# A change to a kernel

A Trainium2 kernel in raw Bass. Each change is traced through the code before it is run; then its result is given, and at the end why.

## The inputs

From the reference program:

~~~python
D_MODEL = 1024
BATCH = 1
SEQ = 256
DEPTH = 1
N_MIXERS = 2
D_RNN = 1280
LRU_BLOCKS = 16
LRU_BLOCK_W = D_RNN // LRU_BLOCKS
CONV_W = 4
LRU_C = 8.0
N_HEADS = 16
N_KV_HEADS = 4
HEAD_DIM = 64
GROUP = N_HEADS // N_KV_HEADS
WINDOW = 128
ATT_BLOCK = WINDOW
Q_DIM = N_HEADS * HEAD_DIM
KV_DIM = N_KV_HEADS * HEAD_DIM
QKV_DIM = Q_DIM + 2 * KV_DIM
N_GROUPS = 4
EXPERTS_PER_GROUP = 8
N_EXPERTS = N_GROUPS * EXPERTS_PER_GROUP
TOP_K = 2
D_EXPERT = 512
MOE_BLOCK = 128
ALPHA = (2 * DEPTH) ** 0.25
BETA = (8 * DEPTH) ** -0.25
LN_EPS = 1e-5
N_REC_LAYERS = (DEPTH + N_MIXERS - 1) // N_MIXERS
N_ATT_LAYERS = DEPTH // N_MIXERS
DEPTH_2 = 2
ALPHA_2 = (2 * DEPTH_2) ** 0.25
BETA_2 = (8 * DEPTH_2) ** -0.25
N_A = (DEPTH_2 + 1) // 2
N_B = DEPTH_2 // 2
D_FF = 2816
ML_HEADS = 4
ML_DQK = D_MODEL // (2 * ML_HEADS)
ML_DV = D_MODEL // ML_HEADS
ML_QK = ML_HEADS * ML_DQK
ML_PROJ = 2 * ML_QK + 2 * D_MODEL + 4 * ML_HEADS
CHUNK = 64
N_Q_HEADS = D_MODEL // HEAD_DIM
BLOCK = 128
def setup_inputs(seed=0):
    out = dict(first_inputs(seed))
    for name, value in second_inputs(seed + 1).items():
        if name != "x":
            out[name + "_2"] = value
    return out
def setup_inputs(seed=0):
    import zlib
    import numpy as np
    out = dict(_drawn_inputs(seed))
    spreads = {}
    factors = {'rec_conv_b': 2.821,
     'rec_b_r': 34.006,
     'rec_b_i': 26.102,
     'moe_b_group': 4.853,
     'moe_b_expert': 4.93,
     'ml_norm_g_2': 26.488,
     'at_sink_2': 31.648}
    for name, (base, spread) in spreads.items():
        noise = np.random.default_rng([zlib.crc32(name.encode()), seed]).standard_normal(out[name].shape)
        drawn = base * np.exp(spread * noise) if base else spread * noise
        out[name] = __import__('jax').numpy.asarray(drawn.astype(out[name].dtype))
    for name, factor in factors.items():
        out[name] = (out[name] * factor).astype(out[name].dtype)
    return out
~~~

## The kernel

This version passes the check below. Parts that the changes do not touch are left out, as marked.

~~~python
from contextlib import ExitStack
import numpy as np
import concourse.bass as bass
from concourse import mybir
F32 = mybir.dt.float32
F32R = mybir.dt.float32r
I32 = mybir.dt.int32
ALU = mybir.AluOpType
ACT = mybir.ActivationFunctionType
AX_X = mybir.AxisListType.X
P = 128
T = 256
TT = T // P
D = 1024
KT = D // P
HALF = 512
D_RNN, BW, CONV = 1280, 80, 4
CH = D_RNN // P
GROUPS = CH // 2
PERIOD = int(np.lcm(BW, P)) // P
def gate_tiles():
    tiles, col = [], 0
    for c in range(PERIOD):
        lo, hi, row = c * P, c * P + P, [(c, 0, P)]
        if lo % BW:
            row.append((c - 1, 0, -(-(BW - lo % BW) // 32) * 32))
        if hi % BW:
            first = (P - hi % BW) // 32 * 32
            row.append((c + 1, first, P - first))
        tiles.append([])
        for a, first, rows in row:
            tiles[c].append((a, first, rows, col))
            col += rows
    return tiles, col
GATE_TILES, GATE_COLS = gate_tiles()
ALPHA = 2.0 ** 0.25
EPS = 1e-5
NG, EPG, NE = 4, 8, 32
C = 64
SLOTS = 2 * T
BLOCKS = T // C
ALPHA_2 = 4.0 ** 0.25
FF, FSTEP = 2816, 256
NSTEP = FF // FSTEP
MLH, DQK, DV = 4, 128, 256
NH, HD, NKV = 16, 64, 4
WINDOW = 128
NEG = -1e30
UNIT = 2048
RING = 12
N_LN = 8
WARM = (0, 8)
SPLIT_NORMS = (1, 3, 4, 6)
NORM_AFTER = (2, 4, 5, 7)
class Own:
    def __init__(self, eng, sem):
        self.eng, self.sem, self.n = eng, sem, 0
    def did(self, ins):
        ins.then_inc(self.sem, 1)
        self.n += 1
        return self.n
    def then(self, ins):
        self.eng.wait_ge(self.sem, self.did(ins))
def build(nc, A, out):
    ctx = ExitStack()
    with ctx:
        def sb(name, shape, dt=F32):
            return ctx.enter_context(nc.sbuf_tensor(name, shape, dt))
        def sem(name):
            return ctx.enter_context(nc.semaphore(name))
        ring = sb("ring", [P, RING, UNIT])
        arena_at = nc.sbuf_base
        arena = sb("arena", [P, 6 * UNIT])
        split = [[nc.alloc_sbuf_tensor_at(f"split_{kind}_{part}", [P, UNIT], F32R,
                                          offset=arena_at + (2 * j + i) * UNIT * 4)
                  for i, part in enumerate(("hi", "lo"))] for j, kind in enumerate("gud")]
        x_tok = sb("x_tok", [P, TT, D])
        xT = sb("xT", [P, KT, T])
        parts_at = nc.sbuf_base
        x_parts = sb("x_parts", [P, 2 * KT * T])
        x_hi, x_lo = [nc.alloc_sbuf_tensor_at(f"x_{part}", [P, KT, T], F32R, offset=parts_at + i * KT * T * 4)
                      for i, part in enumerate(("hi", "lo"))]
        h_hi = sb("h_hi", [P, 2, 2, T], F32R)
        h_lo = sb("h_lo", [P, 2, 2, T], F32R)
        work = sb("work", [P, 4 * T])
        silu = work[:, 0:2 * T].rearrange("p (a t) -> p a t", a=2)
        h_raw = work[:, 2 * T:].rearrange("p (a t) -> p a t", a=2)
        gb_row = sb("gb_row", [P, 2, D])
        ident = sb("ident", [P, P])
        upper = sb("upper", [P, P])
        lower = sb("lower", [P, P])
        strict = sb("strict", [P, P])
        ones = sb("ones", [P, P])
        misc_raw = sb("misc_raw", [8 * CH, P])
        misc = sb("misc", [P, 8 * CH])
        ng_raw = sb("ng_raw", [KT, P])
        ngT = sb("ngT", [P, KT])
        stats = sb("stats", [P, 2, 2, 6])
        mean_var = sb("mean_var", [P, 2, 2])
        rstd = sb("rstd", [P, 2])
        var_eps = sb("var_eps", [P, 2])
        neg_half = sb("neg_half", [P, 8])
        bank = [ctx.enter_context(nc.psum_tensor(f"bank{i}", [P, HALF], F32)) for i in range(8)]
        landed = [sem(f"landed{i}") for i in range(RING)]
        s_x, s_misc, s_gbrow, s_out = sem("s_x"), sem("s_misc"), sem("s_gbrow"), sem("s_out")
        consts, own_dve, own_pool = sem("consts"), sem("own_dve"), sem("own_pool")
        unit = lambda n: ring[:, n % RING, :]
        rec_w_in = A["rec_w_in"][0].rearrange("(k p) n -> p k n", p=P)
# ... lines 109 to 112 left out
        UR = 3 * GROUPS
        UA = 2 * RING
        UM = 6 * NE
        def unit_view(n, k):
            return unit(n).rearrange("p (k n) -> p k n", k=k)
        recA_used = sem("recA_used")
        block = ctx.enter_context(nc.Block())
        G = {}
        for name in ("ln_in", "ln_var", "ln_rstd", "ln_half", "ln_tr", "ln_evac", "ln_lo"):
            G[name] = sem(name)
        r = {n: sem("rec_" + n) for n in ("gelu", "x_sb", "conv", "ri_mm", "tanh", "sqrt",
                                          "t", "y", "const", "q")}
        buf = lambda a: [arena[:, a + g * 512:a + g * 512 + 512].rearrange("p (b t) -> p b t", b=2)
# ... lines 126 to 130 left out
        lam_q = sb("lam_q", [P, 12, CH])
        mo = {n: sem("moe_" + n) for n in (
            "logit", "e1", "e2", "exp1", "exp2", "assign", "rank", "pos", "gath", "gath_ev", "start", "xe",
            "ha", "hb", "silu", "h", "tr", "hT", "y", "ysb", "h0", "diag", "rows", "rows_sb", "sel", "comb")}
        xs = arena[:, 0:KT * 768].rearrange("p (k s) -> p k s", k=KT)
        onehot = arena[:, 6144:7168].rearrange("p (t s) -> p t s", t=TT)
# ... lines 137 to 145 left out
        RT = work
# ... lines 147 to 150 left out
        def rt(a, *shape):
            n = int(np.prod(shape))
            v = RT[:, a:a + n]
            if len(shape) == 2:
                return v.rearrange("p (a b) -> p a b", b=shape[1])
            if len(shape) == 3:
                return v.rearrange("p (a b c) -> p a b c", b=shape[1], c=shape[2])
            return v
# ... lines 159 to 180 left out
        def sync_program(sp):
# ... lines 182 to 213 left out
            def first_free(slot):
                if slot >= UR - RING:
                    sp.wait_ge(recA_used, slot + 1)
                    sp.sem_inc(landed[slot], 16)
                elif slot < UR - RING - 1:
                    sp.wait_ge(recA_used, RING + slot + 1)
                else:
                    sp.wait_ge(G["ln_in"], 2 * TT)
# ... lines 222 to 225 left out
                    def free(j, p=p):
                        if j < 4:
                            sp.wait_ge(mo["ha"] if j < 2 else mo["hb"], 2 * it + p - 1)
                        else:
                            sp.wait_ge(mo["y"], 2 * it + p - 1)
                    expert_loads(2 * it + p, p, free)
            sp.wait_ge(mo["start"], 1)
            over = sp.value_load(start_i[0:1, NE:NE + 1])
            with sp.If(over > C):
                overflow_loads(sp)
            later_loads(sp)
            rows = out[0].rearrange("(t p) d -> t p d", p=P)
            for t in range(TT):
                for hf in range(2):
                    h = slice(hf * HALF, (hf + 1) * HALF)
                    sp.wait_ge(G["ln_half"], 4 * (N_LN - 1) + 2 * t + hf + 1)
                    sp.dma_start(rows[t][:, h], x_tok[:, t, h]).then_inc(s_out, 16)
            sp.wait_ge(s_out, 64)
        in2 = [A["ffn_w_in_2"][l, i].rearrange("(k p) n -> p k n", p=P) for l in range(2) for i in range(2)]
        out2 = [A["ffn_w_out_2"][l, i].rearrange("(k p) d -> p k d", p=P) for l in range(2) for i in range(2)]
        ml_in = A["ml_w_in_2"][0].rearrange("(k p) n -> p k n", p=P)
        ml_out = A["ml_w_out_2"][0].rearrange("(k p) d -> p k d", p=P)
        at_in = A["at_w_in_2"][0].rearrange("(k p) n -> p k n", p=P)
        at_out = A["at_w_out_2"][0].rearrange("(k p) d -> p k d", p=P)
        f_lo = [sem(f"ffn_lo_{k}") for k in "gud"]
        f_hi = [sem(f"ffn_hi_{k}") for k in "gud"]
        f_mm = [sem(f"ffn_mm_{k}") for k in "gud"]
        f_silu, f_h, f_hhi, f_hlo = sem("ffn_silu"), sem("ffn_h"), sem("ffn_hhi"), sem("ffn_hlo")
        mx_tr, mx_act, mx_dve = sem("mix_turned"), sem("mix_act"), sem("mix_dve")
        ml = {n: sem("ml_" + n) for n in ("gp", "af", "l", "logf", "cum", "diag", "q", "k", "v", "o", "qs", "ks", "vs",
                                          "os", "b", "mask", "s", "nm", "exp", "p", "tr", "pt", "h", "h3", "ve", "rs",
                                          "y", "param", "exp0")}
        at = {n: sem("at_" + n) for n in ("k", "v", "q", "ka", "kd", "vd", "qa", "qd", "s", "nm", "p", "tr", "pt", "o",
                                          "ds", "sum", "oe", "iota")}
        FIRST = UA + UM
        units = []
        at_unit = {}
        def add_ffn(f):
            at_unit["f", f] = FIRST + len(units)
            order = [(0, 0), (1, 0)]
            for s_ in range(NSTEP - 1):
                order += [(0, s_ + 1), (1, s_ + 1), (2, s_)]
            order += [(2, NSTEP - 1)]
            for kind, s_ in order:
                at_unit["f", f, kind, s_] = FIRST + len(units)
                if kind < 2:
                    src, k = in2[f][:, :, kind * FF + s_ * FSTEP:kind * FF + (s_ + 1) * FSTEP], KT
                else:
                    src, k = out2[f][:, 2 * s_:2 * s_ + 2, :], 2
                units.append((k, src, (f_lo[kind], NSTEP * f + s_ + 1)))
        def add_columns(name, w, c, used, n):
            for j in range(2):
                at_unit[name, n + j] = FIRST + len(units)
                units.append((4, w[:, 4 * j:4 * j + 4, c * 512:(c + 1) * 512], used))
            return n + 2
        def add_rows(name, w, n, L):
            for j in range(4):
                at_unit[name, n + j] = FIRST + len(units)
                units.append((2, w[:, 2 * j:2 * j + 2, :], (G["ln_in"], 4 * L + 4)))
        add_ffn(0)
        n_ = 0
        for c_, used_ in enumerate(((ml["q"], 2), (ml["k"], 2), (ml["v"], 2), (ml["v"], 4), (ml["o"], 2), (ml["o"], 4))):
            n_ = add_columns("ml", ml_in, c_, used_, n_)
        add_rows("ml", ml_out, n_, 3)
# ... lines 290 to 296 left out
        def unit_used(n):
            if n < FIRST:
                e, j = (n - UA) // 6, (n - UA) % 6
                return (mo["ha"] if j < 2 else mo["hb"] if j < 4 else mo["y"]), e + 1
            return units[n - FIRST][2]
        def later_loads(sp):
            for n in range(FIRST, FIRST + len(units)):
                k, src, _ = units[n - FIRST]
                sp.wait_ge(*unit_used(n - RING))
                sp.dma_start(unit_view(n, k), src).then_inc(landed[n % RING], 16)
        def here(eng, n):
            eng.wait_ge(landed[n % RING], 16 * (n // RING + 1))
        ov = {n: sem("ov_" + n) for n in ("load", "xe", "h", "silu", "hm", "tr", "hT", "y", "ysb", "sel", "comb")}
        def each_overflow(eng):
            with eng.Fori(1, BLOCKS) as b:
                with eng.Fori(0, NE) as e:
                    yield (b - 1) * NE + e, b, e
        def overflow_loads(sp):
            sp.wait_ge(mo["y"], NE)
            for n, b, e in each_overflow(sp):
                sp.wait_ge(ov["y"], n + 1)
                for j in range(6):
                    w = (w1, w3)[j % 2] if j < 4 else w2
                    k0, kn = (4 * (j // 2), 4) if j < 4 else (2 * (j - 4), 2)
                    src = w[bass.ds(e, 1), :, k0:k0 + kn, :].rearrange("e p k f -> (e p) k f")
                    sp.dma_start(unit_view(j, kn), src).then_inc(ov["load"], 16)
        def pool_program(pool):
# ... lines 324 to 336 left out
            nc.gpsimd.iota(iota_s[:], pattern=[[1, SLOTS]], base=0, channel_multiplier=0,
                           allow_small_or_imprecise_dtypes=True).then_inc(consts, 1)
            for j in range(2):
                pool.wait_ge(consts, 6 + j)
                nc.gpsimd.iota(slot_p[64 * j:64 * j + 64, :], pattern=[[0, 1]], base=0, channel_multiplier=1,
                               allow_small_or_imprecise_dtypes=True).then_inc(consts, 1)
            pool.wait_ge(consts, 8)
            nc.gpsimd.iota(i_8m, pattern=[[1, EPG]], base=-64, channel_multiplier=0,
                           allow_small_or_imprecise_dtypes=True).then_inc(consts, 1)
            pool.dma_start(misc_raw[0:CONV * CH, :], A["rec_conv_w"][0].rearrange("k (n p) -> (k n) p", p=P)).then_inc(s_misc, 16)
            for j, name in enumerate(("rec_conv_b", "rec_b_r", "rec_b_i", "rec_lambda")):
# ... lines 348 to 366 left out
        def norm_pool(pool, L):
            g_src, b_src, s = (A["ln_g"], A["ln_b"], L) if L < 2 else (A["ln_g_2"], A["ln_b_2"], L - 2)
            gs = g_src.rearrange("l s d -> (l s) d")[s:s + 1, :]
            bs = b_src.rearrange("l s d -> (l s) d")[s:s + 1, :]
            if L > 0:
                pool.wait_ge(G["ln_half"], 4 * L)
            pool.dma_start(gb_row[:, 0, :], gs.broadcast_to((P, D))).then_inc(s_gbrow, 16)
            pool.dma_start(gb_row[:, 1, :], bs.broadcast_to((P, D))).then_inc(s_gbrow, 16)
            for t in range(TT):
                pool.wait_ge(G["ln_var"], 2 * L + t + 1)
                nc.gpsimd.tensor_tensor(rstd[:, t:t + 1], var_eps[:, t:t + 1], neg_half[:, 0:1], ALU.pow) \
                    .then_inc(G["ln_rstd"], 1)
        def norm_dve(dve, own, L, alpha):
            def residual(t, hf):
                dve.wait_ge(G["ln_in"], 4 * L + 2 * t + hf + 1)
                v = x_tok[:, t, hf * HALF:(hf + 1) * HALF]
                own.then(nc.vector.scalar_tensor_tensor(out=v, in0=v, scalar=alpha, in1=bank[2 * t + hf][:],
                                                        op0=ALU.mult, op1=ALU.add))
                own.did(nc.vector.bn_stats(stats[:, t, hf, :], v))
            def moments(t):
                dve.wait_ge(own_dve, own.n)
                own.then(nc.vector.bn_aggr(mean_var[:, t, :], stats[:, t, :, :].rearrange("p a b -> p (a b)")))
                nc.vector.tensor_scalar(var_eps[:, t:t + 1], mean_var[:, t, 1:2], EPS, None, ALU.add).then_inc(G["ln_var"], 1)
            def centred(t, hf):
                h = slice(hf * HALF, (hf + 1) * HALF)
                own.did(nc.vector.scalar_tensor_tensor(out=x_tok[:, t, h], in0=x_tok[:, t, h], scalar=mean_var[:, t, 0:1],
                                                       in1=gb_row[:, 0, h], op0=ALU.subtract, op1=ALU.mult))
            def scaled(t, hf):
                h = slice(hf * HALF, (hf + 1) * HALF)
                dve.wait_ge(own_dve, own.n)
                dve.wait_ge(G["ln_rstd"], 2 * L + t + 1)
                nc.vector.scalar_tensor_tensor(out=x_tok[:, t, h], in0=x_tok[:, t, h], scalar=rstd[:, t:t + 1],
                                               in1=gb_row[:, 1, h], op0=ALU.mult, op1=ALU.add).then_inc(G["ln_half"], 1)
# ... lines 400 to 422 left out
        def turned(t, b):
            return bank[4 + 2 * t + b][:].rearrange("p (k j) -> p k j", k=4)
        def norm_evac_act(act, L):
            to = x_hi if L in SPLIT_NORMS else xT
            for t in range(TT):
                for b in range(2):
                    act.wait_ge(G["ln_tr"], 4 * L + 2 * t + b + 1)
                    nc.scalar.activation(to[:, 4 * b:4 * b + 4, t * P:(t + 1) * P], turned(t, b), ACT.Copy).then_inc(G["ln_evac"], 1)
        def keep_warm(pe, n):
            for i in range(n):
                nc.tensor.matmul(bank[7][:, 0:P], ident[:], ident[:], start=True, stop=True)
        def norm_pe(pe, L):
            for t in range(TT):
                keep_warm(pe, WARM[t])
                for k in range(KT):
                    if k % 4 == 0:
                        pe.wait_ge(G["ln_half"], 4 * L + 2 * t + k // 4 + 1)
                    i = nc.tensor.transpose(bank[4 + 2 * t + k // 4][:, (k % 4) * P:(k % 4 + 1) * P],
                                            x_tok[:, t, k * P:(k + 1) * P], ident[:])
                    if k % 4 == 3:
                        i.then_inc(G["ln_tr"], 1)
        def xT_ready(pe, L):
            pe.wait_ge(G["ln_evac"], 4 * (L + 1))
# ... lines 446 to 457 left out
        GATE_PIECES = 2 * len(pieces)
        def columns(n, o):
            for b in range(2):
                for k in range(KT):
                    i = nc.tensor.matmul(o[:, b * T:(b + 1) * T], unit_view(n, KT)[:, k, b * P:(b + 1) * P],
                                         xT[:, k, :], start=(k == 0), stop=(k == KT - 1))
            i.then_inc(recA_used, 1)
# ... lines 465 to 530 left out
        def rec_act(act):
            for b in (0, 2):
                act.wait_ge(s_xT0, b + 1)
                nc.scalar.activation(xT[:, 2 * b:2 * b + 2, :], bank[b][:].rearrange("p (a t) -> p a t", a=2), ACT.Copy).then_inc(s_xT0b, 1)
            for g in range(GROUPS):
                act.wait_ge(recA_used, g + 1)
# ... lines 537 to 540 left out
            for g in range(GROUPS + 2):
                if g < GROUPS:
# ... lines 543 to 547 left out
                    nc.scalar.activation(xp[g % 2][:, :, CONV - 1:], bank[(GROUPS + g) % 2][:].rearrange("p (b t) -> p b t", b=2),
                                         ACT.Copy).then_inc(r["x_sb"], 1)
                if g >= 2:
                    q = g - 2
# ... lines 552 to 636 left out
        def moe_pe(pe):
# ... lines 638 to 650 left out
            nc.tensor.matmul(bank[2][:, 0:NE], ones[:], A12[:, 0, :], start=True, stop=False)
            nc.tensor.matmul(bank[2][:, 0:NE], ones[:], A12[:, 1, :], start=False, stop=True).then_inc(mo["rank"], 1)
            pe.wait_ge(mo["pos"], 1)
            for k in range(KT):
# ... lines 655 to 666 left out
            def hidden(e, p, count):
                pe.wait_ge(mo["xe"], e + 1)
                for k in range(KT):
                    for j in range(2):
                        n = 6 * p + 2 * (k // 4) + j
                        if k % 4 == 0:
                            pe.wait_ge(landed[n], count)
                        i = nc.tensor.matmul(bank[4 + p][64 * j:64 * j + 64, :], xe[p][:, k, :], unit_view(n, 4)[:, k % 4, :],
                                             start=(k == 0), stop=(k == KT - 1))
                    if k % 4 == 3:
                        i.then_inc(mo["ha"] if k < 4 else mo["hb"], 1)
            def down(e, p, count):
                pe.wait_ge(mo["hT"], e + 1)
                for k in range(4):
                    n = 6 * p + 4 + k // 2
                    if k % 2 == 0:
                        pe.wait_ge(landed[n], count)
                    for j in range(2):
                        i = nc.tensor.matmul(bank[6][64 * j:64 * j + 64, :], hT_e[p][:, k, :],
                                             unit_view(n, 2)[:, k % 2, j * HALF:(j + 1) * HALF], start=(k == 0), stop=(k == 3))
                i.then_inc(mo["y"], 1)
            def turn(e, p):
                pe.wait_ge(mo["h"], e + 1)
                for k in range(4):
                    i = nc.tensor.transpose(bank[7][:, k * P:(k + 1) * P], h_e[:, k * P:(k + 1) * P], ident[:])
                i.then_inc(mo["tr"], 1)
            def combine(e, p, first=False, last=False):
                pe.wait_ge(mo["ysb"], e + 1)
                pe.wait_ge(mo["sel"], e + 1)
                for t in range(TT):
                    for j in range(2):
                        i = nc.tensor.matmul(bank[2 * t + j][:], pick_e[p][64 * j:64 * j + 64, t * P:(t + 1) * P],
                                             y_e[p][64 * j:64 * j + 64, :], start=first, stop=last, skip_group_check=True)
                        if last:
                            i.then_inc(G["ln_in"], 1)
                if not last:
                    i.then_inc(mo["comb"], 1)
# ... lines 704 to 751 left out
        def moe_dve(dve, own):
# ... lines 753 to 764 left out
            def first_max(dst, values, vmax, n):
                for t in range(TT):
                    own.did(nc.vector.scalar_tensor_tensor(out=dst[:, t, :], in0=values[:, t, :], scalar=vmax[:, t:t + 1],
                                                           in1=i_8m[:, 0:n], op0=ALU.is_ge, op1=ALU.mult))
                dve.wait_ge(own_dve, own.n)
                th(nc.vector.tensor_reduce(v_m, dst, AX_X, ALU.min))
                for t in range(TT):
                    own.did(nc.vector.tensor_scalar(dst[:, t, :], dst[:, t, :], v_m[:, t:t + 1], None, ALU.is_equal))
                dve.wait_ge(own_dve, own.n)
# ... lines 774 to 843 left out
            def select(e, p):
                at_e = place[:, 0, e:e + 1] if isinstance(e, int) else place[:, 0, bass.ds(e, 1)]
                nc.vector.scalar_tensor_tensor(out=pick_e[p], in0=rows_b[:, 0, :], scalar=at_e, in1=rows_b[:, 2, :],
                                               op0=ALU.is_equal, op1=ALU.mult).then_inc(own_sel, 1)
                nc.vector.scalar_tensor_tensor(out=sel_tmp, in0=rows_b[:, 1, :], scalar=at_e, in1=rows_b[:, 3, :],
                                               op0=ALU.is_equal, op1=ALU.mult).then_inc(own_sel, 1)
            def select_sum(p, s):
                nc.vector.tensor_tensor(pick_e[p], pick_e[p], sel_tmp, ALU.add).then_inc(s, 1)
            def expert(e, p, first=False):
                if not first:
                    dve.wait_ge(mo["comb"], e - 1)
                select(e, p)
                dve.wait_ge(own_sel, 2 * e + 2)
                select_sum(p, mo["sel"])
                dve.wait_ge(mo["silu"], e + 1)
                nc.vector.tensor_tensor(h_e[64:128, :], sil_e[64:128, :], bank[4 + p][64:128, :], ALU.mult).then_inc(mo["h"], 1)
                dve.wait_ge(mo["tr"], e + 1)
                nc.vector.tensor_copy(hT_e[p], bank[7][:].rearrange("p (k c) -> p k c", k=4)[:, :, C:]).then_inc(mo["hT"], 1)
# ... lines 862 to 867 left out
            with dve.If(over > C):
                dve.wait_ge(mo["comb"], NE - 1)
                for n, b, e in each_overflow(dve):
# ... lines 871 to 877 left out
                    select_sum(0, ov["sel"])
                    dve.wait_ge(ov["silu"], n + 1)
                    nc.vector.tensor_tensor(h_e[64:128, :], sil_e[64:128, :], bank[4][64:128, :], ALU.mult).then_inc(ov["hm"], 1)
                    dve.wait_ge(ov["tr"], n + 1)
                    nc.vector.tensor_copy(hT_e[0], bank[7][:].rearrange("p (k c) -> p k c", k=4)[:, :, C:]).then_inc(ov["hT"], 1)
            ffn_first_dve(dve, 0)
        def moe_act(act):
# ... lines 885 to 888 left out
            for k in range(0, KT, 2):
                act.wait_ge(mo["gath"], k + 1)
                nc.scalar.activation(xs[:, k, 0:SLOTS], bank[k][:], ACT.Copy).then_inc(mo["gath_ev"], 1)
            def gate(e, p):
                act.wait_ge(mo["hb"], e + 1)
                nc.scalar.activation(sil_e[64:128, :], bank[4 + p][0:64, :], ACT.Silu).then_inc(mo["silu"], 1)
            def keep(e, p, first=False):
                act.wait_ge(mo["y"], e + 1)
                if not first:
                    act.wait_ge(mo["comb"], e - 1)
                nc.scalar.activation(y_e[p], bank[6][:], ACT.Copy).then_inc(mo["ysb"], 1)
            gate(0, 0)
            gate(1, 1)
            keep(0, 0, True)
            gate(2, 0)
            keep(1, 1, True)
            gate(3, 1)
            keep(2, 0)
# ... lines 907 to 912 left out
            with act.If(over > C):
                act.wait_ge(mo["comb"], NE - 1)
                for n, b, e in each_overflow(act):
                    act.wait_ge(ov["h"], n + 2)
                    nc.scalar.activation(sil_e[64:128, :], bank[4][0:64, :], ACT.Silu).then_inc(ov["silu"], 1)
                    act.wait_ge(ov["y"], n + 2)
                    act.wait_ge(ov["comb"], n + 1)
                    nc.scalar.activation(y_e[0], bank[6][:], ACT.Copy).then_inc(ov["ysb"], 1)
        def moe_pool(pool, own):
            pool.wait_ge(mo["start"], 1)
            pool.wait_ge(mo["gath_ev"], KT)
            def pick(e, p):
                at = pool.value_load(start_i[0:1, bass.ds(e, 1)] if not isinstance(e, int) else start_i[0:1, e:e + 1],
                                     min_val=0, max_val=SLOTS)
                nc.gpsimd.tensor_copy(xe[p], xs[:, :, bass.ds(at, C)]).then_inc(mo["xe"], 1)
            pick(0, 0)
            pick(1, 1)
            with pool.Fori(1, NE // 2) as it:
                for p in range(2):
                    pool.wait_ge(mo["hb"], 2 * it + p - 1)
                    pick(2 * it + p, p)
            over = pool.value_load(start_i[0:1, NE:NE + 1])
            with pool.If(over > C):
                pool.wait_ge(mo["hb"], NE)
                for n, b, e in each_overflow(pool):
                    pool.wait_ge(ov["h"], n + 1)
                    at = pool.value_load(start_i[0:1, bass.ds(e, 1)], min_val=0, max_val=SLOTS)
                    nc.gpsimd.tensor_copy(xe[0], xs[:, :, bass.ds(at + C * b, C)]).then_inc(ov["xe"], 1)
        pairs = ((0, 0), (0, 1), (1, 0))
        xp_ = (x_hi, x_lo)
        hp_ = (h_hi, h_lo)
        def slots(f):
            return (split[1], split[0], split[2]) if f == 2 else (split[0], split[1], split[2])
        def place_of(f, kind, s_):
            return slots(f)[0 if kind == 2 and s_ == NSTEP - 1 else kind]
        def up_bank(kind, s_):
            return bank[kind if s_ == 0 else 4 + 2 * (s_ % 2) + kind]
        def slot_free(act, f, kind, s_):
            if kind == 2 and s_ == NSTEP - 1:
                act.wait_ge(f_mm[0], NSTEP * (f + 1))
            elif kind == 2 and s_ > 0:
                act.wait_ge(f_mm[2], (NSTEP - 2) * f + s_)
            elif s_ > 0:
                act.wait_ge(f_mm[kind], NSTEP * f + s_)
            elif f > 0 and kind > 0:
                act.wait_ge(G["ln_in"], 4 * (NORM_AFTER[f - 1] + 1))
            elif f > 0:
                act.wait_ge(f_mm[1], NSTEP * f)
        def split_act(act, f, kind, s_):
            n = at_unit["f", f, kind, s_]
            here(act, n)
            slot_free(act, f, kind, s_)
            nc.scalar.activation(place_of(f, kind, s_)[0][:], unit(n), ACT.Copy).then_inc(f_hi[kind], 1)
        def split_dve(dve, f, kind, s_):
            n = at_unit["f", f, kind, s_]
            dve.wait_ge(f_hi[kind], NSTEP * f + s_ + 1)
            hi, lo = place_of(f, kind, s_)
            nc.vector.tensor_tensor(lo[:], unit(n), hi[:].bitcast(F32), ALU.subtract) \
                .then_inc(f_lo[kind], 1)
        def ffn_first_act(act, f):
            split_act(act, f, 0, 0)
        def ffn_first_dve(dve, f):
            split_dve(dve, f, 0, 0)
        def ffn_act(act, f):
            split_act(act, f, 1, 0)
            for s_ in range(NSTEP):
                c = NSTEP * f + s_
                act.wait_ge(f_mm[0], c + 1)
                if c:
                    act.wait_ge(f_h, c)
                nc.scalar.activation(silu, up_bank(0, s_)[:].rearrange("p (a t) -> p a t", a=2),
                                     ACT.Silu).then_inc(f_silu, 1)
                split_act(act, f, *((0, s_ + 1) if s_ < NSTEP - 1 else (2, s_)))
                act.wait_ge(f_h, c + 1)
                nc.scalar.activation(h_hi[:, s_ % 2], h_raw, ACT.Copy).then_inc(f_hhi, 1)
                if s_ < NSTEP - 1:
                    split_act(act, f, 1, s_ + 1)
                    split_act(act, f, 2, s_)
        def ffn_dve(dve, f):
            split_dve(dve, f, 1, 0)
            for s_ in range(NSTEP):
                c = NSTEP * f + s_
                split_dve(dve, f, *((0, s_ + 1) if s_ < NSTEP - 1 else (2, s_)))
                dve.wait_ge(f_silu, c + 1)
                dve.wait_ge(f_mm[1], c + 1)
                if c:
                    dve.wait_ge(f_hhi, c)
                    dve.wait_ge(f_hlo, c)
                nc.vector.scalar_tensor_tensor(out=h_raw, in0=silu, scalar=0.5,
                                               in1=up_bank(1, s_)[:].rearrange("p (a t) -> p a t", a=2),
                                               op0=ALU.mult, op1=ALU.mult).then_inc(f_h, 1)
                dve.wait_ge(f_hhi, c + 1)
                nc.vector.tensor_tensor(h_lo[:, s_ % 2], h_raw, h_hi[:, s_ % 2].bitcast(F32), ALU.subtract).then_inc(f_hlo, 1)
                if s_ < NSTEP - 1:
                    split_dve(dve, f, 1, s_ + 1)
                    split_dve(dve, f, 2, s_)
        def ffn_pe(pe, f, L):
            n_split = SPLIT_NORMS.index(L)
            def up_first():
                pe.wait_ge(f_lo[0], NSTEP * f + 1)
                w_hi, w_lo = place_of(f, 0, 0)
                for low in range(2):
                    for m in range(2):
                        for k in range(KT):
                            if m == 0 and k % 4 == 0:
                                if low:
                                    pe.wait_ge(G["ln_lo"], 4 * n_split + 2 * (k // 4) + 2)
                                else:
                                    pe.wait_ge(G["ln_evac"], 4 * L + 3 + k // 4)
                            at = slice(k * FSTEP + m * P, k * FSTEP + (m + 1) * P)
                            for w, x in ((w_hi, x_lo),) if low else ((w_hi, x_hi), (w_lo, x_hi)):
                                i = nc.tensor.matmul(up_bank(0, 0)[:, m * T:(m + 1) * T], w[:, at], x[:, k, :],
                                                     start=(not low and m == 0 and k == 0 and w is w_hi),
                                                     stop=(low == 1 and k == KT - 1), skip_group_check=True)
                i.then_inc(f_mm[0], 1)
            def up(kind, s_, c):
                pe.wait_ge(f_lo[kind], c + 1)
                for m in range(2):
                    for k in range(KT):
                        for j, (a, b) in enumerate(pairs):
                            w = place_of(f, kind, s_)[a][:, k * FSTEP + m * P:k * FSTEP + (m + 1) * P]
                            i = nc.tensor.matmul(up_bank(kind, s_)[:, m * T:(m + 1) * T], w, xp_[b][:, k, :],
                                                 start=(k == 0 and j == 0), stop=(k == KT - 1 and j == 2))
                i.then_inc(f_mm[kind], 1)
            def down(s_, c, first=False):
                weights = place_of(f, 2, s_)
                pe.wait_ge(f_hlo, c + 1)
                pe.wait_ge(f_lo[2], c + 1)
                for t in range(TT):
                    for k in range(2):
                        for j, (a, b) in enumerate(pairs):
                            for hf in range(2):
                                w = weights[b][:, k * D + hf * HALF:k * D + (hf + 1) * HALF]
                                i = nc.tensor.matmul(bank[2 * t + hf][:], hp_[a][:, s_ % 2, k, t * P:(t + 1) * P], w,
                                                     start=(first and k == 0 and j == 0), stop=False)
                i.then_inc(f_mm[2], 1)
            def down_last():
                for t in range(TT):
                    for hf in range(2):
                        for s_ in (NSTEP - 2, NSTEP - 1):
                            weights = place_of(f, 2, s_)
                            if t == 0 and hf == 0:
                                pe.wait_ge(f_hlo, NSTEP * f + s_ + 1)
                                pe.wait_ge(f_lo[2], NSTEP * f + s_ + 1)
                            for k in range(2):
                                for j, (a, b) in enumerate(pairs):
                                    w = weights[b][:, k * D + hf * HALF:k * D + (hf + 1) * HALF]
                                    i = nc.tensor.matmul(bank[2 * t + hf][:], hp_[a][:, s_ % 2, k, t * P:(t + 1) * P], w,
                                                         start=False, stop=(s_ == NSTEP - 1 and k == 1 and j == 2))
                        i.then_inc(G["ln_in"], 1)
            base = NSTEP * f
# ... lines 1064 to 1084 left out
        MS = sb("ml_small", [P, 192])
# ... lines 1086 to 1097 left out
        def ms(a, *shape):
            n = int(np.prod(shape))
            v = MS[:, a:a + n]
            return v.rearrange("p (a b) -> p a b", b=shape[1]) if len(shape) == 2 else \
                v.rearrange("p (a b c) -> p a b c", b=shape[1], c=shape[2]) if len(shape) == 3 else v
        gp = MS[:, 0:32].rearrange("p (t d w h) -> p t d w h", t=TT, d=2, w=2)
# ... lines 1104 to 1113 left out
        AS = sb("at_small", [P, 192])
# ... lines 1115 to 1120 left out
        ML_U = lambda n: at_unit["ml", n]
# ... lines 1122 to 1129 left out
            def heads(u0, banks, s):
                for j in range(2):
                    here(pe, ML_U(u0 + j))
                for h in range(MLH):
                    for k in range(KT):
                        w = unit_view(ML_U(u0 + k // 4), 4)[:, k % 4, h * P:(h + 1) * P]
                        i = nc.tensor.matmul(bank[banks[h // 2]][:, (h % 2) * T:(h % 2) * T + T], w, xT[:, k, :],
                                             start=(k == 0), stop=(k == KT - 1))
                    if h % 2:
                        i.then_inc(s, 1)
            def rows(u0, banks, s, free):
                for hf in range(2):
                    for j in range(2):
                        here(pe, ML_U(u0 + 2 * hf + j))
                    for t in range(TT):
                        if free and free[2 * hf + t]:
                            pe.wait_ge(*free[2 * hf + t])
                        for k in range(KT):
                            w = unit_view(ML_U(u0 + 2 * hf + k // 4), 4)[:, k % 4, :]
                            i = nc.tensor.matmul(bank[banks[2 * hf + t]][:], xT[:, k, t * P:(t + 1) * P], w,
                                                 start=(k == 0), stop=(k == KT - 1))
                        i.then_inc(s, 1)
# ... lines 1152 to 1174 left out
            def scores(h):
                for t in range(TT):
                    i = nc.tensor.matmul(bank[2 + h % 2][:, t * T:(t + 1) * T], q_T[:, h, t * P:(t + 1) * P], k_T[:, h, :],
                                         start=True, stop=True)
                i.then_inc(ml["s"], 1)
# ... lines 1180 to 1219 left out
        def ml_act(act):
# ... lines 1221 to 1224 left out
            for j in range(2):
                act.wait_ge(ml["q"], j + 1)
                nc.scalar.activation(q_T[:, 2 * j:2 * j + 2, :], bank[1 + j][:].rearrange("p (a t) -> p a t", a=2),
                                     ACT.Copy).then_inc(ml["qs"], 1)
            for j in range(4):
                hf, t = j // 2, j % 2
                act.wait_ge(ml["o"], j + 1)
                nc.scalar.activation(o_t[:, t, hf * HALF:(hf + 1) * HALF], bank[2 + j][:], ACT.Tanh, scale=0.5).then_inc(ml["os"], 1)
            def exps(h):
                act.wait_ge(ml["nm"], h + 1)
                for t in range(TT):
                    for d in range(2):
                        nc.scalar.activation(Wb[h % 2][:, t, d, :], Wb[h % 2][:, t, d, :], ACT.Exp,
                                             bias=n_m[h % 2][:, t, d:d + 1])
                nc.scalar.activation(floor[h % 2], floor[h % 2], ACT.Exp).then_inc(ml["exp"], 1)
            exps(0)
            exps(1)
            for h in range(MLH):
                act.wait_ge(ml["tr"], h + 1)
                nc.scalar.activation(p_T[h % 2], bank[4][:].rearrange("p (s j) -> p s j", s=TT), ACT.Copy).then_inc(ml["pt"], 1)
                if h + 2 < MLH:
                    exps(h + 2)
# ... lines 1247 to 1357 left out
        def ml_pool(pool, own):
            own.did(nc.gpsimd.memset(mask, 0.0))
            pool.wait_ge(own_pool, own.n)
            nc.gpsimd.affine_select(out=mask[:, 0, :], in_=mask[:, 0, :], compare_op=ALU.is_ge, fill=NEG, base=P,
                                    pattern=[[-1, 3 * P]], channel_multiplier=1).then_inc(ml["mask"], 1)
            nc.gpsimd.affine_select(out=mask[:, 1, :], in_=mask[:, 1, :], compare_op=ALU.is_ge, fill=NEG, base=-P,
                                    pattern=[[1, 3 * P]], channel_multiplier=-1).then_inc(ml["mask"], 1)
            for h in range(MLH):
                pool.wait_ge(ml["ve"], h + 1)
                nc.gpsimd.tensor_tensor(rs4, ve4, neg_half[:, 0:TT], ALU.pow).then_inc(ml["rs"], 1)
# ... lines 1368 to 1370 left out
        NSB = 3
# ... lines 1372 to 1377 left out
        AT_U = lambda n: at_unit["at", n]
# ... lines 1379 to 1405 left out
            def scores(h):
                if h == 0:
                    pe.wait_ge(at["ka"], 1)
                    pe.wait_ge(at["kd"], 1)
                c, r0, g = h // 2, (h % 2) * HD, h // 4
                pe.wait_ge(at["qa"] if c // 2 % 2 == 0 else at["qd"], c // 4 + 1)
                for t in range(TT):
                    i = nc.tensor.matmul(bank[h % 2][:, t * T:(t + 1) * T], qa_T[r0:r0 + HD, c, t * P:(t + 1) * P],
                                         ka_T[r0:r0 + HD, g, :], start=True, stop=True)
                i.then_inc(at["s"], 1)
# ... lines 1416 to 1428 left out
            def mix(h):
                g = h // 4
                pe.wait_ge(at["pt"], h + 1)
                if h % 4 == 0 and g >= 2:
                    pe.wait_ge(at["oe"], g - 1)
                ob = bank[4 + g % 2][:].rearrange("p (t h d) -> p t h d", t=TT, h=4)
                for t in range(TT):
                    for s_ in range(TT):
                        i = nc.tensor.matmul(ob[:, t, h % 4, :], pa_T[h % 2][:, s_, t * P:(t + 1) * P],
                                             va_t[:, s_, g * HD:(g + 1) * HD], start=(s_ == 0), stop=(s_ == 1))
                i.then_inc(at["o"], 1)
# ... lines 1440 to 1449 left out
        def at_act(act):
            act.wait_ge(at["k"], 1)
            nc.scalar.activation(ka_T[:, 0:2, :], bank[0][:].rearrange("p (a t) -> p a t", a=2), ACT.Copy).then_inc(at["ka"], 1)
            for j in (0, 2):
                act.wait_ge(at["q"], j + 1)
                nc.scalar.activation(qa_T[:, 2 * j:2 * j + 2, :], bank[3 + j][:].rearrange("p (a t) -> p a t", a=2), ACT.Copy) \
                    .then_inc(at["qa"], 1)
            def evac(h):
                act.wait_ge(at["tr"], h + 1)
                if h >= 2:
                    act.wait_ge(at["o"], h - 1)
                nc.scalar.activation(pa_T[h % 2], bank[2 + h % 2][:].rearrange("p (s j) -> p s j", s=TT), ACT.Copy).then_inc(at["pt"], 1)
            for h in range(NH):
                act.wait_ge(at["nm"], h + 1)
# ... lines 1464 to 1493 left out
            def finish(g):
                dve.wait_ge(at["sum"], g + 1)
                h4 = slice(4 * g, 4 * g + 4)
                th(nc.vector.tensor_tensor(a_rec[:, :, h4], a_sum[:, :, h4], a_ds[:, :, h4], ALU.add))
                th(nc.vector.reciprocal(a_rec[:, :, h4], a_rec[:, :, h4]))
                dve.wait_ge(at["o"], 4 * g + 4)
                for t in range(TT):
                    i = nc.vector.tensor_tensor(o_tok[:, t, g * 256:(g + 1) * 256].rearrange("p (h d) -> p h d", h=4),
                                                bank[4 + g % 2][:, t * T:(t + 1) * T].rearrange("p (h d) -> p h d", h=4),
                                                a_rec[:, t, h4].unsqueeze(2).broadcast_to((P, 4, HD)), ALU.mult)
                i.then_inc(at["oe"], 1)
# ... lines 1505 to 1530 left out
        def at_pool(pool, own):
            nc.gpsimd.iota(dist, pattern=[[-1, 3 * P]], base=P, channel_multiplier=1,
                           allow_small_or_imprecise_dtypes=True).then_inc(at["iota"], 1)
        @block.tensor
        def _(pe):
# ... lines 1536 to 1594 left out
        def _(sp):
            sync_program(sp)
        @block.gpsimd
        def _(pool):
            pool_program(pool)
_INS = ['x', 'rec_w_in', 'rec_conv_w', 'rec_conv_b', 'rec_w_r', 'rec_b_r', 'rec_w_i', 'rec_b_i', 'rec_lambda',
# ... lines 1601 to 1603 left out
def kernel(**inputs):
# ... lines 1605 to 1610 left out
    for name in _INS:
        a = _np.ascontiguousarray(inputs[name])
        arrays[f"in_{name}_dram"] = a
        args[name] = nc.dram_tensor(f"in_{name}_dram", a.shape, _mybir.dt.from_np(a.dtype), kind="ExternalInput").ap()
    out = nc.dram_tensor("out_0_dram", (1, T, D), F32, kind="ExternalOutput").ap()
# ... lines 1616 to 1619 left out
~~~

## The check

Each version is built for the chip and then run in the instruction-level simulator with its race detector on. The run must end, and the outputs must be finite and agree with the reference within bounds. A version can fail by a data race, a semaphore race, a deadlock, NaN or inf, wrong values, a read of memory that it has not written, or a refusal by the build. The simulator fills memory that was never written with NaN and refuses most reads of bytes that still belong to an earlier tile.

## Change 1, to the kernel above

~~~diff
--- before.py
+++ after.py
@@ -78,8 +78,8 @@
         xT = sb("xT", [P, KT, T])
         parts_at = nc.sbuf_base
         x_parts = sb("x_parts", [P, 2 * KT * T])
-        x_hi, x_lo = [nc.alloc_sbuf_tensor_at(f"x_{part}", [P, KT, T], F32R, offset=parts_at + i * KT * T * 4)
-                      for i, part in enumerate(("hi", "lo"))]
+        x_both = nc.alloc_sbuf_tensor_at("x_both", [P, KT, 2, T], F32R, offset=parts_at)
+        x_hi, x_lo = x_both[:, :, 0, :], x_both[:, :, 1, :]
         h_hi = sb("h_hi", [P, 2, 2, T], F32R)
         h_lo = sb("h_lo", [P, 2, 2, T], F32R)
         work = sb("work", [P, 4 * T])
@@ -250,6 +250,7 @@
         f_lo = [sem(f"ffn_lo_{k}") for k in "gud"]
         f_hi = [sem(f"ffn_hi_{k}") for k in "gud"]
         f_mm = [sem(f"ffn_mm_{k}") for k in "gud"]
+        f_gpart, f_gsum, f_upart, f_usum = sem("ffn_gpart"), sem("ffn_gsum"), sem("ffn_upart"), sem("ffn_usum")
         f_silu, f_h, f_hhi, f_hlo = sem("ffn_silu"), sem("ffn_h"), sem("ffn_hhi"), sem("ffn_hlo")
         mx_tr, mx_act, mx_dve = sem("mix_turned"), sem("mix_act"), sem("mix_dve")
         ml = {n: sem("ml_" + n) for n in ("gp", "af", "l", "logf", "cum", "diag", "q", "k", "v", "o", "qs", "ks", "vs",
@@ -939,14 +940,13 @@
                     at = pool.value_load(start_i[0:1, bass.ds(e, 1)], min_val=0, max_val=SLOTS)
                     nc.gpsimd.tensor_copy(xe[0], xs[:, :, bass.ds(at + C * b, C)]).then_inc(ov["xe"], 1)
         pairs = ((0, 0), (0, 1), (1, 0))
-        xp_ = (x_hi, x_lo)
         hp_ = (h_hi, h_lo)
         def slots(f):
             return (split[1], split[0], split[2]) if f == 2 else (split[0], split[1], split[2])
         def place_of(f, kind, s_):
             return slots(f)[0 if kind == 2 and s_ == NSTEP - 1 else kind]
-        def up_bank(kind, s_):
-            return bank[kind if s_ == 0 else 4 + 2 * (s_ % 2) + kind]
+        def up_bank(kind, m):
+            return bank[4 + 2 * kind + m]
         def slot_free(act, f, kind, s_):
             if kind == 2 and s_ == NSTEP - 1:
                 act.wait_ge(f_mm[0], NSTEP * (f + 1))
@@ -974,37 +974,58 @@
         def ffn_first_dve(dve, f):
             split_dve(dve, f, 0, 0)
         def ffn_act(act, f):
+            def second_part(kind, to, s):
+                for m in range(2):
+                    i = nc.scalar.activation(to[:, m, :], up_bank(kind, m)[:, T:2 * T], ACT.Copy)
+                i.then_inc(s, 1)
             split_act(act, f, 1, 0)
             for s_ in range(NSTEP):
                 c = NSTEP * f + s_
                 act.wait_ge(f_mm[0], c + 1)
                 if c:
                     act.wait_ge(f_h, c)
-                nc.scalar.activation(silu, up_bank(0, s_)[:].rearrange("p (a t) -> p a t", a=2),
-                                     ACT.Silu).then_inc(f_silu, 1)
+                if s_ > 0:
+                    second_part(0, silu, f_gpart)
+                else:
+                    nc.scalar.activation(silu, bank[0][:].rearrange("p (a t) -> p a t", a=2), ACT.Silu).then_inc(f_silu, 1)
                 split_act(act, f, *((0, s_ + 1) if s_ < NSTEP - 1 else (2, s_)))
+                if s_ > 0:
+                    act.wait_ge(f_gsum, c - f)
+                    nc.scalar.activation(silu, silu, ACT.Silu).then_inc(f_silu, 1)
+                act.wait_ge(f_mm[1], c + 1)
+                if c:
+                    act.wait_ge(f_hhi, c)
+                    act.wait_ge(f_hlo, c)
+                second_part(1, h_raw, f_upart)
+                if s_ < NSTEP - 1:
+                    split_act(act, f, 1, s_ + 1)
                 act.wait_ge(f_h, c + 1)
                 nc.scalar.activation(h_hi[:, s_ % 2], h_raw, ACT.Copy).then_inc(f_hhi, 1)
                 if s_ < NSTEP - 1:
-                    split_act(act, f, 1, s_ + 1)
                     split_act(act, f, 2, s_)
         def ffn_dve(dve, f):
+            def add_first_part(kind, to, s):
+                for m in range(2):
+                    i = nc.vector.tensor_tensor(to[:, m, :], up_bank(kind, m)[:, 0:T], to[:, m, :], ALU.add)
+                i.then_inc(s, 1)
             split_dve(dve, f, 1, 0)
             for s_ in range(NSTEP):
                 c = NSTEP * f + s_
+                if s_ > 0:
+                    dve.wait_ge(f_gpart, c - f)
+                    add_first_part(0, silu, f_gsum)
                 split_dve(dve, f, *((0, s_ + 1) if s_ < NSTEP - 1 else (2, s_)))
+                dve.wait_ge(f_upart, c + 1)
+                add_first_part(1, h_raw, f_usum)
                 dve.wait_ge(f_silu, c + 1)
-                dve.wait_ge(f_mm[1], c + 1)
-                if c:
-                    dve.wait_ge(f_hhi, c)
-                    dve.wait_ge(f_hlo, c)
-                nc.vector.scalar_tensor_tensor(out=h_raw, in0=silu, scalar=0.5,
-                                               in1=up_bank(1, s_)[:].rearrange("p (a t) -> p a t", a=2),
+                dve.wait_ge(f_usum, c + 1)
+                nc.vector.scalar_tensor_tensor(out=h_raw, in0=silu, scalar=0.5, in1=h_raw,
                                                op0=ALU.mult, op1=ALU.mult).then_inc(f_h, 1)
+                if s_ < NSTEP - 1:
+                    split_dve(dve, f, 1, s_ + 1)
                 dve.wait_ge(f_hhi, c + 1)
                 nc.vector.tensor_tensor(h_lo[:, s_ % 2], h_raw, h_hi[:, s_ % 2].bitcast(F32), ALU.subtract).then_inc(f_hlo, 1)
                 if s_ < NSTEP - 1:
-                    split_dve(dve, f, 1, s_ + 1)
                     split_dve(dve, f, 2, s_)
         def ffn_pe(pe, f, L):
             n_split = SPLIT_NORMS.index(L)
@@ -1021,18 +1042,25 @@
                                     pe.wait_ge(G["ln_evac"], 4 * L + 3 + k // 4)
                             at = slice(k * FSTEP + m * P, k * FSTEP + (m + 1) * P)
                             for w, x in ((w_hi, x_lo),) if low else ((w_hi, x_hi), (w_lo, x_hi)):
-                                i = nc.tensor.matmul(up_bank(0, 0)[:, m * T:(m + 1) * T], w[:, at], x[:, k, :],
+                                i = nc.tensor.matmul(bank[0][:, m * T:(m + 1) * T], w[:, at], x[:, k, :],
                                                      start=(not low and m == 0 and k == 0 and w is w_hi),
                                                      stop=(low == 1 and k == KT - 1), skip_group_check=True)
                 i.then_inc(f_mm[0], 1)
             def up(kind, s_, c):
                 pe.wait_ge(f_lo[kind], c + 1)
+                if kind == 0 and s_ > 1:
+                    pe.wait_ge(f_gsum, c - f)
+                if kind == 1 and s_ > 0:
+                    pe.wait_ge(f_usum, c)
+                w_hi, w_lo = place_of(f, kind, s_)
                 for m in range(2):
+                    o = up_bank(kind, m)
                     for k in range(KT):
-                        for j, (a, b) in enumerate(pairs):
-                            w = place_of(f, kind, s_)[a][:, k * FSTEP + m * P:k * FSTEP + (m + 1) * P]
-                            i = nc.tensor.matmul(up_bank(kind, s_)[:, m * T:(m + 1) * T], w, xp_[b][:, k, :],
-                                                 start=(k == 0 and j == 0), stop=(k == KT - 1 and j == 2))
+                        at = slice(k * FSTEP + m * P, k * FSTEP + (m + 1) * P)
+                        nc.tensor.matmul(o[:], w_hi[:, at], x_both[:, k].rearrange("p a t -> p (a t)"),
+                                         start=(k == 0), stop=False, skip_group_check=True)
+                        i = nc.tensor.matmul(o[:, 0:T], w_lo[:, at], x_hi[:, k, :], start=False, stop=(k == KT - 1),
+                                             skip_group_check=True)
                 i.then_inc(f_mm[kind], 1)
             def down(s_, c, first=False):
                 weights = place_of(f, 2, s_)
~~~

### Trace

1. The hunks in diff order.
 - Allocation: `x_hi` and `x_lo`, formerly two blocks of KT*T, become interleaved views of `x_both` [P, KT, 2, T] at `parts_at`.
 - Semaphores: `f_gpart, f_gsum, f_upart, f_usum` are added.
 - `xp_` is dropped. `up_bank(kind, m)` becomes banks 4,5 for gate and 6,7 for up.
 - `ffn_act`: copies columns T:2T to `silu` and `h_raw`, applies Silu in place from step 1 on, and moves the split of (1, s_+1).
 - `ffn_dve`: adds columns 0:T into `silu` and `h_raw`, then multiplies in place.
 - `up_first`: writes `bank[0]` directly.
 - `up`: gains waits on `f_gsum` and `f_usum`, one 512-wide matmul and one 256-wide matmul per k.

2. Layout. `x_both` holds 8*2*256 = 4096 fp32 per partition, which is 16384 bytes. `x_parts` holds 2*8*256 = 4096 elements, so it fits exactly. `x_both[:, k]` has inner steps 256 and 1, so "p a t -> p (a t)" is one contiguous run of 512. Do the writers fill these views? `norm_evac_act` writes `to = x_hi` through the name, so it lands in the [:, :, 0, :] half. The writer of `x_lo` is in left-out lines of `norm_dve`. `up_first` waits on its signal `ln_lo`, and both old and new code address it by name. Nothing printed writes through the old offsets.

3. Matmul legality and flags. The output `o[:]` is 512 fp32, exactly one 2 KiB bank, and the moving operand is 512 wide, which the Trainium skill's TensorE page allows. At k=0 the wide matmul has start=True and clears that bank's bits, then overwrites all 512 columns. The `w_lo` matmul adds to columns 0:T with start=False. Gate m=0 and m=1 sit in different banks, so neither clear disturbs the other. Columns 0:T collect w_hi*x_hi + w_lo*x_hi, and columns T:2T collect w_hi*x_lo. Their sum equals the three old `pairs`, so the arithmetic is right.

4. Do banks 6,7 clash at step 0 with the transposes of `norm_pe`? Those put t=1 in banks 6 and 7. The second-step `up(1, 0)` follows `up_first` on PE, and `up_first` waits `ln_evac` to 4L+4 and, in its low pass, `ln_lo` to 4*n_split+4. Both readers have then finished. The last reads of banks 6,7 in a layer precede `f_usum`, then `f_h`, `f_hlo`, `down_last`, `ln_in` and `ln_half`, so the later `keep_warm` write to bank 7 is also behind them.

5. ACT and DVE sharing one bank. ACT reads T:2T of banks 4,5 and signals `f_gpart` on its m=1 copy; DVE waits `f_gpart` before reading 0:T. The Trainium skill's PSUM page counts read against read in one bank as a collision, so this order matters, and it holds. ScalarE's strict FIFO puts both copies ahead of the signal. For up, `f_upart` does the same.

6. SBUF staging. `second_part(0, silu, ...)` follows `act.wait_ge(f_h, c)`, so the previous multiply has read `silu`. `second_part(1, h_raw, ...)` follows waits on `f_hhi` c and `f_hlo` c, the last readers of `h_raw`. The DVE add waits `f_upart` c+1, and the multiply waits `f_usum` c+1 and `f_silu` c+1. In-place Silu waits `f_gsum`. No unordered access is seen here.

7. Counts, by hand. For f=0: `f_gpart` and `f_gsum` get one increment each for s_=1..10, so 10 per FFN. After the add of step s_, `f_gsum` = 10f + s_. With c = 11f + s_, that is c - f. DVE waits `f_gpart` >= c - f and ACT waits `f_gsum` >= c - f, both asking for the present step: s_=1 gives 1, s_=10 gives 10, and for f=1, s_=1, c=12 gives 11 against a base of 10. These agree. `f_usum` gets 11 per FFN and equals c+1 after step s_. In `up(1, s_, c)` the wait `f_usum >= c` asks for step s_-1: for s_=1 it is 1, met by step 0's add. That is right.

8. What does the gate wait in `up` ask for? The line is `pe.wait_ge(f_gsum, c - f)` under `kind == 0 and s_ > 1`. The calls to `up` are in left-out lines, so c must be fixed from printed ones. `up` waits `f_lo[kind] >= c + 1` before reading `place_of(f, kind, s_)`, and `split_dve` brings `f_lo[kind]` to NSTEP*f + s_ + 1 for that slice. A smaller c would read weights whose low part is not yet written. The matching `f_usum >= c` for kind 1 also fits only c = NSTEP*f + s_. So c is 11f + s_.

9. Run f=0.
 - `up_first` brings `f_mm[0]` to 1, and step 0 uses the direct Silu of bank 0.
 - `up(0, 1, 1)`: s_=1 skips the wait, and `f_mm[0]` becomes 2. ACT's step 1 waits `f_mm[0] >= 2`, copies, and `f_gpart` becomes 1. DVE adds, and `f_gsum` becomes 1. Banks 4,5 are free at this value.
 - `up(0, 2, 2)`: PE waits `f_gsum >= 2`.
 - The only increment that gives 2 is DVE's `add_first_part(0, silu, f_gsum)` at s_=2, behind `dve.wait_ge(f_gpart, 2)`.
 - `f_gpart` reaches 2 only from ACT's `second_part(0, silu, f_gpart)` at s_=2, behind `act.wait_ge(f_mm[0], 3)`.
 - `f_mm[0]` reaches 3 only at the end of `up(0, 2, 2)`, which PE has not begun.

10. Could something else feed one of these counts? `f_gsum` and `f_gpart` are new in this diff and each has one incrementing call. `f_mm[0]` is incremented in `up_first` and `up` only, once per gate slice. PE issues in order, so no later instruction can pass the blocked wait. The circle PE → DVE → ACT → PE has no outside exit. The previous slice's sum, 10f + s_ - 1, is what would free the banks; the wait asks for one more.

11. Anything met earlier? The slot order of the moved split (1, s_+1) needs `f_mm[1]` at c+1, already waited on by ACT. DVE's matching split needs `f_hi[1]`, which ACT raises before waiting `f_h` again, so that move makes no cycle. The `x_lo` producer lies in unseen lines but uses a view of the same shape and dtype.

12. Weighing. Layout, flags, bank sharing and `f_usum` close. The gate wait in `up` at s_=2 of the first FFN asks for the sum of the product it is about to compute, on every schedule. The forecast is a hang of PE, ACT and DVE there, before any output is stored.

Verdict before the run: it deadlocks (chance of passing: 3 in 100).

### Result

The version deadlocked.

~~~text
DeadlockException: Deadlock detected!
simulate(): machine quiescent with 48 timeline(s) still parked — deadlock:
  core 0 I-1008: parked on SemWait { wait: SyncWait { sync_type: semaphore, id: 175, ant_name: Some("ffn_gsum"), wait_mode: sem_ge_imm, wait_value: Some(2), wait_reg: None }, receive_overhead_ns: 29 }
  core 0 I-1025: parked on DeviceA
~~~

## Trying a fix

Step 9 found it: I-1008 is parked on semaphore 175, `ffn_gsum`, for 2, the value that `c - f` gives in `up(0, 2, 2)`. Only 1 can have arrived. The repair must ask for the previous slice's sum, `c - f - 1`; I-1025's entry is cut.

~~~diff
--- before.py
+++ after.py
@@ -1050,5 +1050,5 @@
                 pe.wait_ge(f_lo[kind], c + 1)
                 if kind == 0 and s_ > 1:
-                    pe.wait_ge(f_gsum, c - f)
+                    pe.wait_ge(f_gsum, c - f - 1)
                 if kind == 1 and s_ > 0:
                     pe.wait_ge(f_usum, c)
~~~

At `s_` = 2 of the first FFN the wait becomes 1, and at `s_` = 2 of the second it becomes 11, each the previous slice's sum. That sum follows both engines' reads of banks 4 and 5, so reuse stays guarded. `f_usum >= c` already has the right count. The remaining risk is a fault hidden behind the hang, in the left-out PE call order or `x_lo` writer; the printed waits and slot reuse close, so a pass is likely. Chance of passing: 90 in 100.

The patched version passed the check.

The run shows that the value `c - f - 1` can be reached and that nothing behind the hang fails the check; the patched version was not run on a chip. The patch cures the fault and gives up no part of the change. In the try, "must ask" is too strong: `split_dve` of (0, `s_`) follows the add of step `s_` - 1 in DVE's queue, so `f_lo[0]` >= c + 1 already stands behind that sum. The printed lines show no other count to mend.

## Why change 1 failed

The rule comes from the code: a wait before a bank is reused may ask for no more than the release of its previous use, since here each later increment depends on the product that the wait holds back. Before the change, gate products alternated between two banks from the second slice on, and `f_lo[0]` came after the earlier Silu had read them.

A chip would hang too, since the semaphore could never reach the value asked; the Trainium skill's page on debugging hangs lists unsatisfiable semaphore waits as a cause.

The trace in hindsight. The forecast was right. Steps 8 to 10 decided it: they fixed c as 11f + `s_` and closed the circle. Step 8 inferred c from the printed `f_lo` wait because the calls to `up` are left out; the run agrees with it. Step 4 took the order of `up_first` and `up(1, 0)` from left-out calls. Step 2 left the `x_lo` writer unseen. The patched version keeps that layout, the ACT and DVE staging and the `f_usum` waits, so the simulator accepts them; it settles nothing about the chip.

To carry over. When a change adds a wait before a producer reuses banks, write out which trip's increment supplies the value: it must never be one that depends on the product about to be computed, and this wait or another must cover the release of the previous use.
